# A change to a kernel

A Trainium2 kernel in raw Bass. Each change is traced through the code before it is run; then its result is given, and at the end why.

## The inputs

From the reference program:

~~~python
D_MODEL = 1024
BATCH = 1
SEQ = 256
DEPTH = 2
GRID_W = 64
CTX_LEN = 256
HEAD_DIM = 64
MIX_WIDTH = D_MODEL
A_HEADS = 6
A_KV = 2
A_WINDOW = 128
A_BLOCK = 128
B_HEADS = 4
B_KV = 2
B_BLOCK = 128
C_HEADS = 6
NA_KH = 8
NA_KW = 16
D_FF = 2816
ROPE_THETA = 10000.0
EPS = 1e-6
N_MOD = 9
NEG = -1e30
KV_WIDTHS = (A_KV, A_KV, B_KV, B_KV, C_HEADS, C_HEADS)
W_IN_COLS = MIX_WIDTH + sum(KV_WIDTHS) * HEAD_DIM
DEPTH_2 = 1
RWKV_HEADS = 8
RWKV_HEAD_DIM = 64
RWKV_DIM = RWKV_HEADS * RWKV_HEAD_DIM
RWKV_W_LORA = 64
RWKV_A_LORA = 64
RWKV_G_LORA = 128
RWKV_GN_EPS = 64e-5
MLA_HEADS = 8
MLA_Q_LORA = 256
MLA_KV_LORA = 128
MLA_NOPE_DIM = 64
MLA_ROPE_DIM = 32
MLA_V_DIM = 64
MLA_DIM = MLA_HEADS * MLA_V_DIM
ROPE_BASE = 10000.0
DIFF_HEADS = 4
DIFF_QK_DIM = 64
DIFF_V_DIM = 2 * DIFF_QK_DIM
DIFF_DIM = DIFF_HEADS * DIFF_V_DIM
REL_BUCKETS = 32
REL_MAX_DISTANCE = 128
CONV_WIDTH = 3
N_BRANCHES = 3
Q_BLOCK = 128
NORM_EPS = 1e-6
MLA_COLS = MLA_Q_LORA + MLA_KV_LORA + MLA_ROPE_DIM
def setup_inputs(seed=0):
    out = dict(first_inputs(seed))
    for name, value in second_inputs(seed + 1).items():
        if name != "x":
            out[name + "_2"] = value
    return out
def setup_inputs(seed=0):
    import zlib
    import numpy as np
    out = dict(_drawn_inputs(seed))
    spreads = {}
    factors = {'norm_ffn1': 8.0,
     'norm_mix': 8.0,
     'q_norm_glob': 8.0,
     'k_norm_glob': 8.0,
     'sink_win': 8.0,
     'rpb_nbr': 8.0,
     'norm_ffn2': 8.0,
     'b_gate_2': 2.699,
     'rwkv_w2_2': 38.654,
     'rwkv_a0_2': 5.447,
     'rwkv_k_k_2': 22.506,
     'rwkv_k_a_2': 3.374,
     'rwkv_ln_w_2': 16.006,
     'rwkv_ln_b_2': 36.051,
     'mla_q_norm_2': 8.0,
     'mla_kv_norm_2': 7.249,
     'diff_subln_2': 12.447,
     'ffn_conv_b_2': 13.861,
     'norm_ffn_2': 5.307}
    for name, (base, spread) in spreads.items():
        noise = np.random.default_rng([zlib.crc32(name.encode()), seed]).standard_normal(out[name].shape)
        drawn = base * np.exp(spread * noise) if base else spread * noise
        out[name] = jnp.asarray(drawn.astype(out[name].dtype))
    for name, factor in factors.items():
        out[name] = (out[name] * factor).astype(out[name].dtype)
    return out
~~~

## The kernel

This version passes the check below. Parts that the changes do not touch are left out, as marked.

~~~python
import numpy as np
import concourse.bass as bass
from concourse import mybir
from concourse.alu_op_type import AluOpType as ALU
F32 = mybir.dt.float32
F32R = mybir.dt.float32r
I32 = mybir.dt.int32
ACT = mybir.ActivationFunctionType
AX = mybir.AxisListType
P = 128
D = 1024
KC = D // P
S = 256
# ... lines 14 to 30 left out
MH = 8
MN, MR = 64, 32
# ... lines 33 to 38 left out
MLA_SCALE = (MN + MR) ** -0.5
# ... lines 40 to 111 left out
def const_columns():
# ... lines 113 to 124 left out
    c.add("rope_sign", 1)
# ... lines 126 to 137 left out
def constants():
# ... lines 139 to 175 left out
    put("rope_sign", np.where(p % 32 < 16, -1.0, 1.0)[:, None])
# ... lines 177 to 215 left out
def panel_array(name, inp):
# ... lines 217 to 253 left out
    if kind == "mla_in":
        cq = pairs(tiles(w2[:, rw:rw + 256]))
        kr = [rw + 384 + i for i in range(32)]
        swapped = kr[16:] + kr[:16]
        return np.concatenate([cq, pairs(tiles(w2, [rw + 256 + i for i in range(128)]
# ... lines 259 to 274 left out
def lay_out(inp):
# ... lines 276 to 314 left out
    uq = np.asarray(inp["mla_w_uq_2"][0]).reshape(2, P, MH, MN + MR).transpose(1, 0, 2, 3)
    half = MR // 2
    uq = np.concatenate([uq, uq[..., MN + half:], uq[..., MN:MN + half]], 3)
    ukv = np.asarray(inp["mla_w_ukv_2"][0]).reshape(P, MH, 2, MN).transpose(0, 2, 1, 3)
    small = np.concatenate([
        uq.reshape(P, -1), ukv.reshape(P, -1),
# ... lines 321 to 333 left out
SM_UQ, SM_UKV = 0, 2 * MH * P
SM_WA = SM_UKV + 2 * MH * MN
# ... lines 336 to 340 left out
    def after(self, *marks):
        for m in marks:
            if m is None:
                continue
            if isinstance(m, list):
                self.after(*m)
                continue
            sem, value = m
            if self.seen.get(sem.name, 0) < value:
                self.q.wait_ge(sem, value)
                self.seen[sem.name] = value
    def do(self, instruction):
        self.n += 1
        instruction.then_inc(self.sem, 1)
        return (self.sem, self.n)
# ... lines 356 to 370 left out
class Stream:
# ... lines 372 to 381 left out
        self.slot, self.there, self.before = {}, {}, {}
# ... lines 383 to 400 left out
        before = self.before[kind][n.base]
# ... lines 402 to 416 left out
        before = None
# ... lines 418 to 444 left out
    def split(self, ph, j):
# ... lines 446 to 451 left out
        a.activation(self.hi[to][:, 0:n], raw[:, 0:n], ACT.Copy).then_inc(self.s_hi, 1)
# ... lines 453 to 455 left out
    def split_piece(self, ph, k, piece):
# ... lines 457 to 460 left out
        if piece == 0:
# ... lines 462 to 464 left out
            self.first_half = a.do(a.q.activation(self.hi[to][:, cols], self.raw[slot][:, cols], ACT.Copy))
        elif piece == 2:
            a.q.activation(self.hi[to][:, cols], self.raw[slot][:, cols], ACT.Copy).then_inc(self.s_hi, 1)
# ... lines 468 to 479 left out
    def split_hi(self, ph, k, i):
# ... lines 481 to 486 left out
        r = a.q.activation(self.hi[to][:, cols], self.raw[slot][:, cols], ACT.Copy)
# ... lines 488 to 505 left out
        after = PHASES[k + 1] if k + 1 < len(PHASES) else None
# ... lines 507 to 577 left out
def build(nc, ins, out):
    class e:
        pass
    e.T = Engine(nc, nc.tensor, "pe_done")
# ... lines 582 to 618 left out
    def cst(name, width=P, k=0):
        o = CC.at[name] + k
        if o >= CC.kept:
            return tables[0][:, o - tables[1]:o - tables[1] + width]
        return const[:, o:o + width]
# ... lines 624 to 668 left out
        for hh in range(6):
# ... lines 670 to 872 left out
    def norm(streams, coeff, then, twice=False, rd=None):
# ... lines 874 to 919 left out
        def wide_hi(g, par, marks):
# ... lines 921 to 926 left out
            return [act.do(act.q.activation(wide(to_hi, g), by_two(sil[par][:, :]), ACT.Copy))]
# ... lines 928 to 932 left out
        before = None
# ... lines 934 to 985 left out
    def finish_hidden(n, dst, sq0):
        def finish(m, par, G):
            k = Count(sq0 + m.base, m.step, m.reg)
            act.q.wait_ge(st.s_ev, G.plus(1))
            act.q.activation(dst[0][:, at(m), 0:n], prod[par][:, 0:n], ACT.Copy).then_inc(s_hh, 1)
# ... lines 991 to 1040 left out
    def residual(m, bank, n, gate, off=0):
# ... lines 1042 to 1092 left out
        for hh in range(DH):
# ... lines 1094 to 1113 left out
    for l in range(L1):
# ... lines 1115 to 1235 left out
        def tile_out(kind, c, n, j, bank, done):
            def evacuate():
                act.after(done)
                if kind == "v":
                    r = act.do(act.q.activation(v_feat[:, :], bank[:, :], ACT.Copy))
                elif (kind, c) in squares:
                    gain, t = ("q_gain", qT) if kind == "q" else ("k_gain", kT)
                    act.do(act.q.activation(squares[kind, c][:, 0:n], bank[:, 0:n], ACT.Square))
                    r = act.do(act.q.activation(t[:, c, 0:n], bank[:, 0:n], ACT.Copy, scale=vcol((gain, l))))
                elif kind == "q":
                    r = act.do(act.q.activation(qT[:, c, 0:n], bank[:, 0:n], ACT.Copy, scale=HD ** -0.5))
                else:
                    r = act.do(act.q.activation(kT[:, c, :], bank[:, :], ACT.Copy))
# ... lines 1249 to 1252 left out
        def v_turn(c):
# ... lines 1254 to 1260 left out
            def evacuate():
                act.after(done)
                prepared["v", c] = bank_free[j] = act.do(act.q.activation(
                    vt[:, :, c * P:(c + 1) * P], bank[:, :].rearrange("p (t c) -> p t c", t=4), ACT.Copy))
# ... lines 1265 to 1471 left out
        copied = [None]
        def transposes(i, s):
# ... lines 1474 to 1476 left out
            pe.after(m["norm"], copied[0])
# ... lines 1478 to 1489 left out
            copied[0] = act.do(act.q.activation(dst, src, ACT.Copy))
            m["copied"] = copied[0]
        def values(i):
# ... lines 1493 to 1498 left out
            pe.after(prepared["v", kc], marks[i]["copied"], quads_done.get(quad - 1))
# ... lines 1500 to 1505 left out
        def split_y(i):
# ... lines 1507 to 1511 left out
            hi = act.do(act.q.activation(y_hi[:, c, col], banks[5][:, 0:S], ACT.Copy))
# ... lines 1513 to 1563 left out
    for engine in (pe, act, dve):
# ... lines 1565 to 1613 left out
    trig = place("trig", [P, 2, S], trig_at)
# ... lines 1615 to 1628 left out
    cq, ckv = gates_at(12, 2), gates_at(14, 1)[:, 0, :]
    rp = slice(64, 96)
    krr = gates_at(15, 2)
# ... lines 1632 to 1647 left out
            for kc in range(2 * q, 2 * q + 2):
                pe.after(ready[kc])
                for b in range(2):
                    r = three(side_target(0, b), tile_of(slot, b * KC + kc), chunk_of(u_one, kc, 0, S), kc == 0, kc == KC - 1)
        for kc in range(4 * (q % 2), 4 * (q % 2) + 4) if n else ():
            if name == "diff_in" and k >= 4:
                w = (whi[slot][:, kc * 256:(kc + 1) * 256], wlo[slot][:, kc * 256:(kc + 1) * 256])
                r = three(side_target(n, b), chunk_of(u_one, kc, b * P, b * P + P), w, kc == 0, kc == KC - 1)
            else:
                r = three(side_target(n, b), tile_of(slot, b * KC + kc), chunk_of(u_one, kc, 0, S), kc == 0, kc == KC - 1)
        if q == 3:
            r.then_inc(st.s_pe, 1)
    def side_evac(n):
        name, k = side_list[n]
        act.q.wait_ge(st.s_pe, PHASE[name].first + k + 1)
        if name == "rwkv_in":
            for b in range(2):
                c = RWKV_ORDER[2 * k + b]
                buf = shift[(2 * k + b) % 4]
                act.after(mixed.get(RWKV_ORDER[2 * k + b - 4]) if k >= 2 else None)
                copied = act.do(act.q.activation(buf[:, 1:S + 1], side_target(n, b), ACT.Copy))
                r = act.q.activation(mix[:, c, :], side_target(n, b), ACT.Copy, scale=rest_mu[:, c:c + 1])
                if b == 0:
                    scaled = act.do(r)
                    dve.after(copied, scaled)
                else:
                    r.then_inc(s_side, 1)
                    dve.after(copied, (s_side, n + 1))
                mixed[c] = dve.do(dve.q.scalar_tensor_tensor(out=mix[:, c, :], in0=buf[:, 0:S], scalar=vcol("mu", c),
                                                             in1=mix[:, c, :], op0=ALU.mult, op1=ALU.add))
            return
        if name == "diff_in":
            if k >= 4:
                r = act.q.activation(gates_at(2 * k, 2),
                                     banks[6 + n % 2][:, :].rearrange("p (t c) -> p t c", t=2), ACT.Copy)
            else:
                dst, c = (qd, 2 * k) if k < 2 else (kd, 2 * k - 4)
                for b in range(2):
                    r = act.q.activation(dst[:, c + b, :], side_target(n, b), ACT.Copy,
                                         scale=HD ** -0.5 if k < 2 else 1.0)
        elif name == "mla_in" and k == 0:
            for b in range(2):
                r = act.q.activation(cq[:, b, :], side_target(n, b), ACT.Copy)
        elif name == "mla_in":
            act.q.activation(ckv[:, :], side_target(n, 0), ACT.Copy)
            for x in range(2):
                r = act.q.activation(krr[rp, x, :], side_target(n, 1)[64 + 32 * x:96 + 32 * x, :], ACT.Copy)
        else:
            for b in range(2):
                c = 2 * GATE_ORDER[k] + b
                act.after(gates_free[c])
                r = act.q.activation(gates_at(c, 1)[:, 0, :], side_target(n, b), ACT.Identity, bias=vcol("b_gate_2", c))
        r.then_inc(s_side, 1)
    def side_panels():
        for n in range(len(side_list)):
            for q in range(4):
                side_quarter(n, q)
                if q == 0 and n >= 1:
                    side_flush(n)
                name, k = side_list[n + 1] if n + 1 < len(side_list) else ("branch", 0)
                if n < 16:
                    if q == 0 and n > 0:
                        st.split(PHASE[name], Count(k))
                else:
                    for piece in ((0,), (1, 2), (3,), ())[q]:
                        st.split_piece(PHASE[name], k, piece)
                yield
        side_flush(len(side_list))
    def side_flush(n):
        if side_at[0] < n:
            side_evac(n - 1)
            side_at[0] = n
    side = side_panels()
    def dense(quarters):
        for _ in range(quarters):
            next(side, None)
            side_quarters[0] += 1
    def side_done(name, k):
        n = side_list.index((name, k))
        assert side_at[0] > n, (name, k)
# ... lines 1728 to 1733 stand in the diff
        z = dve.do(dve.q.tensor_copy(ang, prow[rp, :]))
        dve.after(z)
        z = dve.do(dve.q.tensor_scalar(ang, ang, cst("inv_freq", 1)[rp], None, ALU.mult))
        dve.after(z)
        z = dve.do(dve.q.tensor_scalar(turns, ang, float(np.float32(1 / (2 * np.pi))), ROUND, ALU.mult, ALU.add))
        dve.after(z)
        z = dve.do(dve.q.tensor_scalar(turns, turns, ROUND, None, ALU.subtract))
        yield
        for part_of_turn in TWO_PI:
            dve.after(z)
            z = dve.do(dve.q.scalar_tensor_tensor(out=ang, in0=turns, scalar=-part_of_turn, in1=ang, op0=ALU.mult, op1=ALU.add))
        dve.after(z)
        pi = float(np.nextafter(np.float32(np.pi), np.float32(0)))
        z = dve.do(dve.q.tensor_scalar(ang, ang, pi, -pi, ALU.min, ALU.max))
        dve.after(z)
        z = dve.do(dve.q.scalar_tensor_tensor(out=cos_t, in0=ang, scalar=-1.0, in1=ang, op0=ALU.mult, op1=ALU.min))
        dve.after(z)
        yield dve.do(dve.q.tensor_scalar(cos_t, cos_t, float(np.pi / 2), None, ALU.add))
    for i in range(4):
        dense(2)
        x2 = scaled_rows("norm_final", [], range(2 * i, 2 * i + 2))
    dense(1)
    act.after(mixed[12], mixed[13])
    m1 = act.do(act.q.activation(mix[:, 13, :], mix[:, 13, :], ACT.Sigmoid))
    m0 = act.do(act.q.activation(mix[0:64, 12, :], mix[0:64, 12, :], ACT.Tanh))
    dense(2)
    pe.after(m0, mixed[12], wag_ready, (s_side, 1), x2[-1])
    for c in range(4):
        z = pe.q.matmul(banks[c][:, 0:S], wag[0:64, c * P:(c + 1) * P], mix[0:64, 12, :], start=True, stop=True)
    zdone = pe.do(z)
    for c in range(4):
        z = pe.q.matmul(banks[4 + c // 2][:, (c % 2) * S:(c % 2 + 1) * S], wag[64:128, c * P:(c + 1) * P], mix[64:128, 12, :], start=True, stop=True)
    adone = pe.do(z)
    act.after(zdone)
    for c in range(4):
        sg = act.do(act.q.activation(dec[:, c, :], banks[c][:, 0:S], ACT.Sigmoid, bias=vcol("w0", c)))
    dve.after(sg)
    z0 = dve.do(dve.q.memset(W1[:, 0, :], 1.0))
    z1 = dve.do(dve.q.memset(Pb[:, :, :, 0:1], 1.0))
    dve.after(z0)
    for c in range(4):
        for k in range(NCH):
            scanned = dve.do(dve.q.tensor_tensor_scan(Pb[:, c, k, 1:CH + 1], W1[:, 0, :], dec[:, c, k * CH:(k + 1) * CH],
                                                      0.0, ALU.mult, ALU.add))
    act.after(adone)
    for c in range(4):
        ag = act.do(act.q.activation(aa[:, c, :], banks[4 + c // 2][:, (c % 2) * S:(c % 2 + 1) * S],
                                       ACT.Sigmoid, bias=vcol("a0", c)))
    dense(2)
    pe.after(sg, m1)
    for c in range(4):
        z = pe.q.matmul(banks[c][:, 0:S], wag[:, 512 + c * P:512 + (c + 1) * P], mix[:, 13, :], start=True, stop=True)
    gdone = pe.do(z)
    act.after(gdone)
    for c in range(4):
        gg_done = act.do(act.q.activation(gg[:, c, :], banks[c][:, 0:S], ACT.Copy))
    dve.after(*[mixed[c] for c in range(4, 8)])
    for c in range(4):
        kk0 = dve.do(dve.q.tensor_scalar(kk[:, c, :], K_[:, c, :], vcol("k_k", c), None, ALU.mult))
    dve.after(ag)
    for c in range(4):
        t = dve.do(dve.q.tensor_scalar(bonus[:, c, :], aa[:, c, :], -1.0, vcol("k_a", c), ALU.add, ALU.mult))
    dve.after(t)
    kp = dve.do(dve.q.scalar_tensor_tensor(out=flat4(K_), in0=flat4(bonus[:, :, :]), scalar=1.0, in1=flat4(K_),
                                           op0=ALU.add, op1=ALU.mult))
    act.after(scanned, z1)
    passed = Pb[:, :, :, 1:CH + 1].rearrange("p c k t -> p (c k) t")
    grown = act.do(act.q.activation(dec[:, :, :].rearrange("p c (k t) -> p (c k) t", k=NCH), passed, ACT.Exp,
                                    scale=float(np.exp(-0.5))))
    act.after(grown)
    faded = act.do(act.q.activation(passed, passed, ACT.Exp, scale=-float(np.exp(-0.5))))
    lv = vcol("lambda", 0, 4 * HD).rearrange("p (a b d) -> p a b d", a=2, b=2)
    t = dve.do(dve.q.tensor_tensor(lamt[:, :].rearrange("p (a d) -> p a d", a=2), lv[:, :, 0, :], lv[:, :, 1, :], ALU.mult))
    dve.after(t)
    lam_sums = dve.do(dve.q.tensor_reduce(out=lam[:, 0:2], in_=lamt[:, :].rearrange("p (a d) -> p a d", a=2), axis=AX.X,
                                          op=ALU.add))
    act.after(kk0)
    sqk = act.do(act.q.activation(flat4(vT[:, :, :]), flat4(kk[:, :, :]), ACT.Square))
    act.after(lam_sums)
    lam_exp = act.do(act.q.activation(lam[:, 0:2], lam[:, 0:2], ACT.Exp))
# ... lines 1814 to 1914 left out
                    z = pe.q.matmul(banks[at_bank[c]][halves[hp], k * 2 * CH:(k + 1) * 2 * CH], part(src, c + off, k, hp),
                                    AR[halves[hp], c, k, :, :].rearrange("p a t -> p (a t)"), start=True, stop=True)
            z = pe.do(z)
            dve.after(z, tab2_ready)
            dve.after(gdone, *[mixed[x] for x in range(14)])
            mn_done = dve.do(dve.q.tensor_tensor(CP[i][:, c, :, :, :].rearrange("p k a t -> p k (a t)"),
                                                 banks[at_bank[c]][:, :].rearrange("p (k n) -> p k n", k=NCH),
                                                 mask, ALU.mult))
            masked_products.append(mn_done)
    dve.after(lam_exp)
    t = dve.do(dve.q.tensor_tensor(lam[:, 2:3], lam[:, 1:2], lam[:, 0:1], ALU.subtract))
    dve.after(t)
    lam_ready = dve.do(dve.q.tensor_scalar(lam[:, 3:4], lam[:, 2:3], -LAMBDA_INIT, None, ALU.add))
    betaT, kapT = kk, R
    id64 = [cst("ident")[halves[hp], 64 * hp:64 * hp + 64] for hp in range(2)]
    dense(1)
    pe.after(mn_done, tab2_ready)
    for i, (src, dst) in enumerate(((aa[:, :, :], betaT[:, :, :]), (K_, kapT), (V_, vT[:, :, :]))):
        z = both(lambda c, k, hp: pe.q.matmul(bank16(2 * i, c, k, hp), src[halves[hp], c, k * CH:(k + 1) * CH], id64[hp],
                                              start=True, stop=True))
        act.after(z, mn_done)
        for j in range(2):
            trd = act.do(act.q.activation(flat4(dst)[:, 512 * j:512 * j + 512], banks[2 * i + j][:, :], ACT.Copy))
    Tm, Xm, Mm = aa, dec, V_
    dve.after(trd)
    ident_rows = cst("ident64", CH).rearrange("p (o n) -> p o n", o=1).to_broadcast([P, 16, CH])
    def v16(t):
        return t.rearrange("p c (k t) -> p (c k) t", k=NCH)
    MabT = CP[0][:, :, :, 0, :].rearrange("p c k t -> p (c k) t")
    def masked(n):
        lev = cst("level", CH, n * CH).rearrange("p (o n) -> p o n", o=1).to_broadcast([P, 16, CH])
        return dve.do(dve.q.tensor_tensor(v16(Mm), MabT, lev, ALU.mult))
    def products(first_bank, left, right):
        for c in range(4):
            for k in range(NCH):
                for hp in range(2):
                    z = pe.q.matmul(bank16(first_bank, c, k, hp), part(left, c, k, hp), right(c, k, hp), start=True, stop=True)
        return pe.do(z)
    mask_done = masked(0)
    dve.after(mask_done)
    e1 = dve.do(dve.q.tensor_tensor(v16(TT[:, :, :]), ident_rows, v16(Mm), ALU.subtract))
    dense(2)
    pe.after(mask_done, trd)
    mt = products(4, Mm, lambda c, k, hp: cst("ident64", CH)[halves[hp], :])
    dve.after(mt, e1)
    mask_done = masked(1)
    for j in range(2):
        rows8 = cst("ident64", CH).rearrange("p (o n) -> p o n", o=1).to_broadcast([P, 8, CH])
        level_added = dve.do(dve.q.tensor_tensor(v16(Tm[:, :, :])[:, 8 * j:8 * j + 8, :], rows8,
                                                 banks[4 + j][:, :].rearrange("p (x t) -> p x t", t=CH), ALU.subtract))
    dense(2)
    pe.after(e1)
    for n in range(1, 6):
        final = n == 5
        pe.after(mask_done, level_added)
        mt = products(0, Mm, lambda c, kk_, hp: part(Tm, c, kk_, hp))
        act.after(mt)
        act.do(act.q.activation(flat4(Xm[:, :, :])[:, 0:512], banks[0][:, :], ACT.Copy))
        mt_copied = act.do(act.q.activation(flat4(Xm[:, :, :])[:, 512:1024], banks[1][:, :], ACT.Copy))
        if not final:
            dve.after(mt)
            mask_done = masked(n + 1)
        dense(1)
        pe.after(mt_copied)
        if not final:
            products(2, TT, lambda c, kk_, hp: part(Xm, c, kk_, hp))
        tmt = products(4, Xm, lambda c, kk_, hp: part(TT, c, kk_, hp))
        dve.after(tmt)
        for t_, first_bank in ((Tm, 2), (TT, 4))[final:]:
            for j in range(2):
                cols = slice(512 * j, 512 * j + 512)
                level_added = dve.do(dve.q.tensor_tensor(flat4(t_[:, :, :])[:, cols], flat4(t_[:, :, :])[:, cols],
                                                         banks[first_bank + j][:, :], ALU.subtract))
        if n == 1:
            turn_angles = angles()
            next(turn_angles)
        elif n == 2:
            angles_ready = next(turn_angles)
        elif n == 3:
            act.after(angles_ready)
# ... lines 1995 to 2000 stand in the diff
    YT = K_
    smalls_at = common_at + 8192
    smalls = place("uq_ukv", [P, SM_WA], smalls_at)
    assert smalls_at + 4 * SM_WA <= smalls_at + 14336
    s_small = nc.alloc_semaphore("uq_ukv_loaded")
    pool.after(tmt, mt_copied, level_added)
    pool.q.dma_start(smalls[:, :], ins["small"][:, 0:SM_WA]).then_inc(s_small, 16)
    sm_ready = (s_small, 16)
    rest_of_map(map_ready, (2, 3))
    dve.after(level_added)
    state = dve.do(dve.q.memset(St[:, :, :], 0.0))
    pe.after(level_added, state)
    act.after(level_added)
    def heads(fn):
        for c in range(4):
            for hp in range(2):
                r = fn(c, hp)
        return pe.do(r)
    def col4(b, c, hp):
        return banks[b][halves[hp], c * CH:(c + 1) * CH]
    latent_spread = place("latent_spread", [P, 4, P], smalls_at + 12288)
    latent_squares = [sil[1][:, 0:S], sil[1][:, S:2 * S], sil[0][:, S:2 * S]]
    latent_done = {}
    def latent_norm():
        act.after(side_done("mla_in", 0), side_done("mla_in", 1))
        for i in range(2):
            act.do(act.q.activation(latent_squares[i], cq[:, i, :], ACT.Square))
        sq = act.do(act.q.activation(latent_squares[2], ckv[:, :], ACT.Square))
        yield
        pe.after(sq)
        for t in range(2):
            for i in range(2):
                pe.q.matmul(banks[4][:, t:t + 1], latent_squares[i][:, t * P:(t + 1) * P], cst("ones", 1), start=(i == 0), stop=(i == 1))
        for t in range(2):
            z = pe.q.matmul(banks[4][:, 2 + t:3 + t], latent_squares[2][:, t * P:(t + 1) * P], cst("ones", 1), start=True, stop=True)
        z = pe.do(z)
        act.after(z)
        act.do(act.q.activation(latent_roots[:, 0:2], banks[4][:, 0:2], ACT.Sqrt, bias=cst("eps", 1), scale=1.0 / (2 * P)))
        z = act.do(act.q.activation(latent_roots[:, 2:4], banks[4][:, 2:4], ACT.Sqrt, bias=cst("eps", 1), scale=1.0 / P))
        dve.after(z)
        z = dve.do(dve.q.reciprocal(latent_roots[:, 0:4], latent_roots[:, 0:4]))
        dve.after(z, side_done("mla_in", 1), trig_ready)
        for i in range(4):
            spread_done = dve.do(dve.q.tensor_scalar(latent_spread[:, i, :], cst("ident"), latent_roots[:, i:i + 1], None, ALU.mult))
        yield
        pe.after(spread_done)
        z = pe.do(pe.q.matmul(banks[5][:, :], cst("ones"), latent_spread[:, :, :].rearrange("p a b -> p (a b)"), start=True, stop=True))
        z1 = dve.do(dve.q.tensor_tensor(krr[rp, 0, :], krr[rp, 0, :], cos_t, ALU.mult))
        z2 = dve.do(dve.q.tensor_tensor(krr[rp, 1, :], krr[rp, 1, :], sin_t, ALU.mult))
        dve.after(z)
        for i in range(2):
            dve.do(dve.q.scalar_tensor_tensor(out=cq[:, i, :], in0=cq[:, i, :], scalar=query_gain[:, i:i + 1],
                                              in1=banks[5][:, 0:S], op0=ALU.mult, op1=ALU.mult))
        latent_done["latents"] = dve.do(dve.q.scalar_tensor_tensor(
            out=ckv[:, :], in0=ckv[:, :], scalar=vcol("mla_kv_norm"), in1=banks[5][:, S:2 * S], op0=ALU.mult, op1=ALU.mult))
        latent_done["turned"] = z2
        yield
    latent = latent_norm()
    ycopied = None
    for k in range(NCH):
        def w1(c, hp):
            pe.q.matmul(col4(0, c, hp), CP[1][halves[hp], c, k, 0, :], part(vT, c, k, hp), start=True, stop=False)
            return pe.q.matmul(col4(0, c, hp), AR[halves[hp], c, k, 0, :], St[halves[hp], c, :], start=False, stop=True)
        z = heads(w1)
        act.after(z)
        z = act.do(act.q.activation(W1[:, :, :].rearrange("p c t -> p (c t)"), banks[0][:, 0:256], ACT.Copy, scale=-1.0))
        dense(1)
        pe.after(z)
        z = heads(lambda c, hp: pe.q.matmul(col4(1, c, hp), part(TT, c, k, hp), W1[halves[hp], c, :], start=True, stop=True))
        act.after(z)
        ud = act.do(act.q.activation(U[:, :, :].rearrange("p c t -> p (c t)"), banks[1][:, 0:256], ACT.Copy))
        dense(1)
        pe.after(ud)
        def new_state(c, hp):
            pe.q.matmul(col4(3, c, hp), part(betaT, c, k, hp), U[halves[hp], c, :], start=True, stop=False)
            return pe.q.matmul(col4(3, c, hp), kapT[halves[hp], c, k * CH:(k + 1) * CH], part(vT, c, k, hp),
                               start=False, stop=True)
        ns = heads(new_state)
        pe.after(ycopied)
        def outputs(c, hp):
# ... lines 2081 to 2093 left out
        ycopied = act.do(act.q.activation(YT[:, :, k * CH:(k + 1) * CH],
                                          banks[2][:, 0:256].rearrange("p (c t) -> p c t", c=4), ACT.Copy))
# ... lines 2096 to 2104 left out
    def split_to(hi, lo, src, *marks):
        act.after(*marks)
        z = act.do(act.q.activation(hi, src, ACT.Copy))
# ... lines 2108 to 2157 left out
    Q = place("mla_q", [P, MH, S], q_at)
    K2 = place("mla_k", [P, MH, S], q_at + 8192)
    vm = place("mla_v", [P, 2, 512], CP_at - 4096)
    assert q_at + 16384 <= CP_at - 4096 and attn_at + 16384 + 3072 + 2048 <= trig_at
    def causal_attention(name, units, score, prepare, n_maps, pv, stat, free, probs, probs_t, twin, before):
# ... lines 2163 to 2207 left out
        def transposes(i):
            qt = units[i][-1]
            pe.after(mk[i]["norm"], turned_free.get("copied"))
            for t in range(qt + 1):
                r = pe.q.transpose(banks[0][:, t * P:(t + 1) * P], probs[i % N_PROBS][:, 0, t * P:(t + 1) * P], cst("ident"))
            mk[i]["transposed"] = pe.do(r)
            pair = i // 2
            act.after(mk[i]["transposed"], mk[2 * (pair - 2) + 1]["pv"] if pair >= 2 else None)
            mk[i]["copied"] = turned_free["copied"] = act.do(act.q.activation(
                probs_t[pair % 2][:, 0:qt + 1, qt * P:(qt + 1) * P],
                banks[0][:, 0:(qt + 1) * P].rearrange("p (t q) -> p t q", t=qt + 1), ACT.Copy))
        def values(i):
            if units[i][-1] == 0:
                return
            pair = i // 2
            bank = banks[1][:, 0:S]
            pe.after(mk[i]["copied"], mk[i - 1]["copied"], turned_free.get("read"))
            r = pv(units[i], probs_t[pair % 2], bank)
            mk[i]["pv"] = pe.do(r)
            if name == "diff":
                for t in range(2):
                    gates_free[8 + 2 * (pair // 2) + t] = mk[i]["pv"]
            free[pair] = turned_free["read"] = finish_head(name, units[i], bank, mk[i]["pv"])
        scores(0)
        for i in range(len(units) + 3):
            if n_maps == 1 and i + 1 < len(units):
                scores(i + 1)
            if i < len(units):
                exponentials(i)
            if 1 <= i <= len(units):
                normalise(i - 1)
            if 2 <= i < len(units) + 2:
                transposes(i - 2)
            if i >= 3:
                values(i - 3)
            yield
            if n_maps == 2 and i + 1 < len(units):
                scores(i + 1)
    turned_free = {"copied": rwkv_out["centred"], "read": rwkv_out["centred"]}
    def finish_head(name, uu, bank, mark):
        if name == "diff":
            act.after(mark)
            return act.do(act.q.activation(diff_out[:, uu[0], :], bank[:, 0:S], ACT.Copy))
        hh = uu[0]
        rows_ = halves[hh % 2]
        dve.after(mark, rwkv_out["done"])
        t = dve.do(dve.q.tensor_copy(o_hi[1][rows_, hh // 2, :], bank[rows_, 0:S]))
        dve.after(t)
        return dve.do(dve.q.tensor_tensor(o_lo[1][rows_, hh // 2, :], bank[rows_, 0:S],
                                          o_hi[1][rows_, hh // 2, :].bitcast(F32), ALU.subtract))
    def diff_score(uu, m, bank):
        hh, qt = uu
        return pe.q.matmul(bank[:, 0:(qt + 1) * P], qd[halves[m], hh, qt * P:(qt + 1) * P],
                           kd[halves[m], hh, 0:(qt + 1) * P], start=True, stop=True)
    def diff_prepare(uu, m, bank):
        hh, qt = uu
        w = (qt + 1) * P
        dve.after(rel_ready[hh])
        return dve.do(dve.q.tensor_tensor(bank[:, 0:w], bank[:, 0:w], rel[:, hh, qt * P:qt * P + w], ALU.add))
    def diff_pv(uu, pt, bank):
        hh, _ = uu
        pe.q.matmul(bank[:, 0:S], vd(0, hh), pt[:, 0, :], start=True, stop=False)
        return pe.q.matmul(bank[:, P:S], vd(1, hh), pt[:, 1, P:S], start=False, stop=True)
    uq = smalls[:, SM_UQ:SM_UKV].rearrange("p (k h c) -> p k h c", k=2, h=MH)
    ukv = smalls[:, SM_UKV:SM_WA].rearrange("p (x n) -> p x n", x=2)
    mla_ready = {}
    def mla_inputs():
        dve.after(rwkv_out["done"], latent_done["turned"])
        kr_done = dve.do(dve.q.tensor_tensor(
            K2[rp, :, :], krr[rp, 0:1, :].to_broadcast([32, MH, S]), krr[rp, 1:2, :].to_broadcast([32, MH, S]), ALU.add))
        pe.after(latent_done["latents"], sm_ready, rwkv_out["spread_read"])
        act.after(rwkv_out["done"])
        for t in range(2):
            z = pe.q.matmul(banks[2 + t][:, :], ckv[:, t * P:(t + 1) * P], ukv[:, 1, :], start=True, stop=True)
        z = pe.do(z)
        act.after(z)
        for t in range(2):
            mla_ready["v"] = act.do(act.q.activation(vm[:, t, :], banks[2 + t][:, :], ACT.Copy))
        yield
        qfree = [mla_ready["v"], mla_ready["v"]]
        dve.after(kr_done)
        for hh in range(MH):
# ... lines 2290 to 2308 stand in the diff
    def diff_norm():
        act.after(*heads_done, mla_ready["all"])
        dve.after(*heads_done, mla_ready["all"])
        t = act.do(act.q.activation(diff_squares[:, :, :], diff_out[:, :, :], ACT.Square))
        gain = dve.do(dve.q.tensor_scalar(lam[:, 0:1], vcol("subln"), 1.0 - LAMBDA_INIT, None, ALU.mult))
        yield
        pe.after(mla_ready["all"])
        z = token_sums(diff_squares, t, banks[2], cst("ones", 1))
        act.after(z)
        z = act.do(act.q.activation(roots[:, 0:8], banks[2][:, 0:8], ACT.Sqrt, bias=cst("sub_eps", 1), scale=1.0 / P))
        dve.after(z)
        z = dve.do(dve.q.reciprocal(roots[:, 0:8], roots[:, 0:8]))
        rows = diff_squares[:, :, :].rearrange("p c (t f) -> p (c t) f", f=P)
        dve.after(z)
        z = dve.do(dve.q.tensor_copy(rows, roots[:, 0:8].rearrange("p (a o) -> p a o", o=1).to_broadcast([P, 8, P])))
        yield
        z = feature_spread(rows, z, 2)
        dve.after(z, gain)
        for i in range(2):
            t = dve.do(dve.q.scalar_tensor_tensor(out=diff_out[:, 2 * i:2 * i + 2, :], in0=diff_out[:, 2 * i:2 * i + 2, :],
                                                  scalar=lam[:, 0:1], in1=banks[2 + i][:, :].rearrange("p (c t) -> p c t", c=2),
                                                  op0=ALU.mult, op1=ALU.mult))
        yield
        rwkv_out["diff"] = split_to(o_hi[2][:, :, :], o_lo[2][:, :, :], diff_out[:, :, :], t)
        yield
    def mla_score(uu, m, bank):
        hh, qt = uu
        pe.after(mla_ready[hh], mla_ready["v"])
        return pe.q.matmul(bank[:, 0:(qt + 1) * P], Q[0:96, hh, qt * P:(qt + 1) * P], K2[0:96, hh, 0:(qt + 1) * P],
                           start=True, stop=True)
    def mla_prepare(uu, m, bank):
        hh, qt = uu
        return dve.do(dve.q.tensor_tensor(bank[:, qt * P:(qt + 1) * P], bank[:, qt * P:(qt + 1) * P], cst("causal"), ALU.add))
    def mla_pv(uu, pt, bank):
        hh, _ = uu
        rows_ = halves[hh % 2]
        pe.q.matmul(bank[rows_, 0:S], vm[:, 0, hh * HD:(hh + 1) * HD], pt[:, 0, :], start=True, stop=False)
        return pe.q.matmul(bank[rows_, P:S], vm[:, 1, hh * HD:(hh + 1) * HD], pt[:, 1, P:S], start=False, stop=True)
    diff_free, mla_free, last_of = {}, {}, {}
    pe.after(side_done("diff_in", 5), latent_done["latents"], scan_over)
    dve.after(lam_ready, scan_over)
    act.after(scan_over)
    diff_units = [(hh, qt) for hh in range(DH) for qt in range(2)]
    diff_heads = causal_attention("diff", diff_units, diff_score, diff_prepare, 2, diff_pv, diff_stat, diff_free,
                                  diff_probs, diff_probs_t, last_of, {})
    builder = None
    for i in range(len(diff_units)):
        next(diff_heads)
        if i == 0:
            dense(2)
        if builder is None:
            if next(epilogue, "over") == "over":
                builder = mla_inputs()
        if builder is not None:
            next(builder, None)
        dense(1 + i % 2 + (i == 1))
    mla_units = [(hh, qt) for hh in range(MH) for qt in range(2)]
    mla_heads = causal_attention("mla", mla_units, mla_score, mla_prepare, 1, mla_pv, mla_stat, mla_free,
                                 mla_probs, mla_probs_t, {}, last_of)
    tail = None
    for i in range(len(mla_units) + 3):
        next(mla_heads, None)
        next(diff_heads, None)
        if i == 3:
            heads_done = list(diff_free.values())
        if tail is None and next(builder, "over") == "over" and i >= 3:
            gates_free.update({c: mla_ready["all"] for c in range(12, 17)})
            tail = diff_norm()
        if tail is not None:
            next(tail, None)
        dense(1 if i < 3 else 2)
    dense(4 * len(side_list))
    assert tail is not None and next(tail, None) is None and "diff" in rwkv_out
    mla_ends = [list(mla_free.values())]
    pe.after(rwkv_out["done"], rwkv_out["diff"], last_of["exp"], (s_side, len(side_list)))
    act.after((s_side, len(side_list)))
    s_br = nc.alloc_semaphore("branch_merged")
    def branch_multiply(par, part, slot):
        for b in (0, 2, 1):
            if b == 1 and mla_ends:
# ... lines 2389 to 2447 left out
    def up_evac(m, par, G, done):
# ... lines 2449 to 2452 left out
        for b in range(2):
            act.q.activation(cu[par][:, b, 2:S + 2], banks[2 * par + b][:, 0:S], ACT.Copy)
# ... lines 2455 to 2474 left out
    def up_hidden(m, par):
        k = Count(h0 + m.base, m.step, m.reg)
        act.q.wait_ge(s_cp, m.plus(1))
        act.q.activation(hid2[0][:, at(m), :], prod[par][:, 0:S], ACT.Copy).then_inc(s_hh, 1)
# ... lines 2479 to 2504 left out
        add_square(at(m), S, count=Count(q0 + m.base, m.step, m.reg))
# ... lines 2506 to 2527 left out
~~~

## The check

Each version is built for the chip and then run in the instruction-level simulator with its race detector on. The run must end, and the outputs must be finite and agree with the reference within bounds. A version can fail by a data race, a semaphore race, a deadlock, NaN or inf, wrong values, a read of memory that it has not written, or a refusal by the build. The simulator fills memory that was never written with NaN and refuses most reads of bytes that still belong to an earlier tile.

## Change 1, to the kernel above

~~~diff
--- before.py
+++ after.py
@@ -1728,6 +1728,7 @@
         return (s_side, n + 1)
     R, K_, V_ = mix[:, 0:4, :], mix[:, 4:8, :], mix[:, 8:12, :]
     cos_t, sin_t = [trig[rp, i, :] for i in range(2)]
+    swapped_sin = trig[96:128, 1, :]
     turns, ang = cos_t, sin_t
     def angles():
         dve.after(pr_ready)
@@ -1995,6 +1996,8 @@
             trig_done = [act.do(act.q.activation(cos_t, cos_t, ACT.Sin)), act.do(act.q.activation(sin_t, ang, ACT.Sin))]
         elif n == 4:
             dve.after(*trig_done)
+            trig_copied = dve.do(dve.q.tensor_scalar(swapped_sin, sin_t, cst("rope_sign", 1)[rp], None, ALU.mult))
+            dve.after(trig_copied)
             trig_ready = dve.do(dve.q.tensor_scalar(sin_t, sin_t, cst("rope_sign", 1)[rp], None, ALU.mult))
             dve.do(dve.q.tensor_scalar(query_gain[:, :], vcol("mla_q_norm", 0, 2), MLA_SCALE, None, ALU.mult))
         dense(2)
@@ -2290,19 +2293,22 @@
             bank = banks[2 + hh % 2]
             pe.after(qfree[hh % 2])
             for i in range(2):
-                pe.q.matmul(bank[0:96, 0:S], uq[:, i, hh, 0:96], cq[:, i, :], start=(i == 0), stop=(i == 1))
-            for i in range(2):
-                pe.q.matmul(bank[rp, S:2 * S], uq[:, i, hh, 96:128], cq[:, i, :], start=(i == 0), stop=(i == 1))
-            zq = pe.do(pe.q.matmul(bank[0:64, S:2 * S], ukv[:, 0, hh * MN:(hh + 1) * MN], ckv[:, :], start=True, stop=True))
+                zq = pe.q.matmul(bank[:, 0:S], uq[:, i, hh, :], cq[:, i, :], start=(i == 0), stop=(i == 1))
+            if hh % 2 == 0:
+                zq = pe.q.matmul(bank[:, S:2 * S], ukv[:, 0, hh * MN:(hh + 2) * MN], ckv[:, :], start=True, stop=True)
+            zq = pe.do(zq)
             act.after(zq)
-            act.do(act.q.activation(Q[0:64, hh, :], bank[0:64, 0:S], ACT.Copy))
-            a2 = act.do(act.q.activation(K2[0:64, hh, :], bank[0:64, S:2 * S], ACT.Copy))
+            copied = act.do(act.q.activation(Q[0:64, hh, :], bank[0:64, 0:S], ACT.Copy))
+            if hh % 2 == 0:
+                for x in range(2):
+                    copied = keys_copied = act.do(act.q.activation(K2[0:64, hh + x, :], bank[64 * x:64 * x + 64, S:2 * S], ACT.Copy))
             dve.after(zq, mla_ready.get(hh - 2))
             d1 = dve.do(dve.q.tensor_tensor(Q[rp, hh, :], bank[rp, 0:S], cos_t, ALU.mult))
-            d2 = dve.do(dve.q.tensor_tensor(krr[rp, hh % 2, :], bank[rp, S:2 * S], sin_t, ALU.mult))
+            d2 = dve.do(dve.q.tensor_tensor(krr[rp, hh % 2, :], bank[96:128, 0:S], swapped_sin, ALU.mult))
             dve.after(d1, d2)
             d3 = dve.do(dve.q.tensor_tensor(Q[rp, hh, :], Q[rp, hh, :], krr[rp, hh % 2, :], ALU.add))
-            mla_ready[hh] = qfree[hh % 2] = [a2, d3]
+            qfree[hh % 2] = [copied, d3]
+            mla_ready[hh] = [copied, keys_copied, d3]
             yield
         mla_ready["all"] = [zq] + qfree
     diff_squares = place("diff_squares", [P, DH, S], smalls_at + 4096)
~~~

### Trace

1. The hunks, in order.
 - Hunk 1 names `swapped_sin = trig[96:128, 1, :]`, rows of `trig` beside `sin_t` (rows 64:96).
 - Hunk 2 adds, at n == 4, a DVE `tensor_scalar` from `sin_t` into `swapped_sin` with `rope_sign`, then a wait on it before the in-place signing of `sin_t`.
 - Hunk 3 changes the MLA head loop. The query matmul is 128 columns wide into `bank[:, 0:S]`. The key matmul runs on even hh for two heads into `bank[:, S:2S]`. ACT makes one Q copy, plus two K2 copies on even hh. `d2` reads `bank[96:128, 0:S]` and `swapped_sin`. `qfree` and `mla_ready` are rebuilt. Banks are `banks[2 + hh % 2]`.

2. Sine table: is the copied value the signed sine, signed once? `dve.after(*trig_done)` waits for both ACT `Sin` writes. `trig_copied` then reads the unsigned `sin_t` and multiplies by `rope_sign[64:96]`. `dve.after(trig_copied)` stands before the in-place multiply, so the in-place write cannot overtake the read. Both tables hold sign × sine. The input and pointer scalar both start at 64 and the output at 96, which are quadrant starts. There is one SBUF tensor input.

3. Are rows 96:128 of `trig` available? `place("trig", [P, 2, S], trig_at)` covers all 128 partitions. The printed assertion keeps `attn_at + 16384 + 3072 + 2048 <= trig_at`, so the attention buffers it counts end below the table. The first writes to `trig`, in `angles`, come at n == 1, before this write at n == 4. Any other tenant of those bytes is in omitted lines. No printed line puts one there.

4. Weights and columns. `lay_out` builds uq per head as 64 + 32 + 16 + 16 = 128 columns: nope, rope, then the second rope half, then the first. `uq[:, i, hh, :]` therefore puts nope in rows 0:64, rope in 64:96 and swapped rope in 96:128 of `bank[:, 0:S]`. The old code sent columns 96:128 to `bank[rp, S:2S]`, which carries the same numbers. Row 96+j is multiplied by `swapped_sin` row 96+j, a copy of signed sine row 64+j, so the product is unchanged. SBUF and PSUM inputs both start at 96, the output `krr[rp, hh % 2]` at 64. Only one tensor input is in PSUM, so the operand rule for VectorE holds.

5. Keys. `ukv` is (x, h, n) flattened, so `hh*MN:(hh+2)*MN` is 128 columns: head hh goes to rows 0:64 and head hh+1 to rows 64:128. For hh = 0 columns 0:128 are read, for hh = 6 columns 384:512, the end of the 512-wide block. The copy with x = 1 moves `bank[64:128, S:2S]` to `K2[0:64, hh+1, :]`. Moving ACT data across partitions already occurs in `krr[rp, x, :]` read from `side_target(n, 1)[96:128, :]`.

6. Accumulation bits. By the Trainium skill's PSUM page, a start clears bits over the whole bank in the written quadrants, not data. The i = 0, 1 query pair is finished before the key matmul starts, so no open group is cut. The queue completes matmuls in order, so `pe.do(zq)` on the last one covers all three. On odd hh it covers the i == 1 matmul. No matmul addresses more than 256 of the bank's 512 columns.

7. Marks, by hand.
 - hh = 0: bank 2 is gated by `mla_ready["v"]`. ACT copies Q0, K0, K1. `copied` and `keys_copied` are both K1's mark. `qfree[0] = [K1, d3]`.
 - hh = 1: bank 3, no key matmul. ACT copies Q1. `mla_ready[1]` holds Q1's mark, the K1 mark from hh = 0 and d3, so head 1's score is ordered behind its keys.
 - hh = 2: PE waits for `qfree[0]`, whose K1 mark follows every ACT read of bank 2 and whose d3 follows d1 and d2. K2[2] and K2[3] are written and bank 2 is free to be overwritten.
 - hh = 6 writes K6 and K7. hh = 7 uses bank 3, and `mla_ready["all"]` takes the last zq with both `qfree` lists, which hold K7's mark and d3 of heads 6 and 7.
 
 Nested lists are unpacked by `after`. `mla_ready.get(hh - 2)` is None for hh < 2 and is skipped. The rewrite of `krr[rp, hh % 2]` waits for the d3 of hh - 2, and for `kr_done` at the start. No wait points at an increment that comes later, so no cycle appears.

8. Early writes to K2. Head hh+1 is now written one trip sooner. `act.after(rwkv_out["done"])` precedes every copy, and rows 0:64 are disjoint from the rows 64:96 that `kr_done` wrote. The early head therefore has the same guard as head 0.

9. Bank sharing between ACT and DVE. Formerly ACT read quadrants 0 and 1 while DVE read quadrant 2. Now, on even hh, ACT's x = 1 copy reads `bank[64:128, S:2S]`, quadrants 2 and 3, while DVE's d1 reads `bank[64:96, 0:S]` and d2 reads `bank[96:128, 0:S]`. Is there an order? `act.after(zq)` and `dve.after(zq, mla_ready.get(hh - 2))` give none between them. ACT runs two copies first. By the skill's cycle table each takes about (172 + 256)/1.2 ≈ 357 ns, so x = 1 starts near 715 ns. d1 and d2 take about (120 + 256)/0.96 ≈ 392 ns each, ending near 785 ns. An overlap in quadrant 3 is possible. The PSUM page calls a read beside a read on one bank × quadrant a collision on silicon.

10. What does that mean for this check? Both sides only read, and in disjoint columns, so no byte has an unordered writer and values do not depend on order. The Trainium skill describes the silicon collision, not whether the simulator's detector counts two reads. This place stays open and is the main risk. Every conflict involving a write is closed: PE's rewrite of the bank waits for `qfree`, which covers both readers.

11. Weighing. Values, shapes, partition starts, accumulation bits and readiness marks all agree. The riskiest new access is the x = 1 read of `bank[64:128, S:2S]` beside d1 and d2. Its overwrite is closed by `qfree[hh % 2] = [copied, d3]`, but its overlap with DVE reads is closed by no line. Should the detector count reads against reads per bank and quadrant, the failure would be a bank conflict. Otherwise the version should run clean. The forecast leans to a pass, with that reservation.

Verdict before the run: it passes the check (chance of passing: 62 in 100).

### Result

The version failed with a data race.

~~~text
PsumBankConflict: PSUM bank conflict (core 0): DVE READ(bank1) and the earlier Activation READ(bank1) both use PSUM bank 2, partitions 64-95, and nothing orders them: the earlier instruction is Activation instruction #1046 and engine DVE is only synchronized with Activation instructions through #1039.
Prior Instruction I-14374 : ACT Activation out=[dt.float32@mla_k_14059_set+256:[[2048, 64], [1, 256]]] in=[dt.float32@bank1_set+65792:[[1024, 64], [1, 256]], 0, 1, 0] func=ActivationFunctionType.Copy  update:S[act_done]++1
Current Instruction I-14376 : DVE TensorTensor wait:S[pe_done]>=314 out=[dt.float32@mla_q_14058_set+131072:[[2048, 32], [1, 256]]] in=[dt.float32@bank1_set+65536:[[1024, 32], [1, 256]], dt.float32@trig_11484_set+32768:[[512, 32], [1, 256]]] op=AluOpType.mult  update:S[dve_done]++1
~~~

## Trying a fix

Step 9 found this fault. At hh = 0, Activation #1046 is the x = 1 copy, reading `bank[64:128, S:2 * S]` into `K2[0:64, 1, :]`. DVE's `d1` reads partitions 64-95 of bank 2 but is synchronized only through #1039. DVE must wait for `keys_copied`.

~~~diff
--- before.py
+++ after.py
@@ -2303,5 +2303,5 @@
                 for x in range(2):
                     copied = keys_copied = act.do(act.q.activation(K2[0:64, hh + x, :], bank[64 * x:64 * x + 64, S:2 * S], ACT.Copy))
-            dve.after(zq, mla_ready.get(hh - 2))
+            dve.after(zq, keys_copied, mla_ready.get(hh - 2))
             d1 = dve.do(dve.q.tensor_tensor(Q[rp, hh, :], bank[rp, 0:S], cos_t, ALU.mult))
             d2 = dve.do(dve.q.tensor_tensor(krr[rp, hh % 2, :], bank[96:128, 0:S], swapped_sin, ALU.mult))
~~~

On even heads `d1` and `d2` now follow both key copies, which closes quadrants 2 and 3. On odd heads the mark is already seen, and ACT and DVE read different quadrants. The next use of the bank waits for `qfree`. The copies need `zq` and marks issued earlier, never `d1`, so no cycle arises. What remains is a fault after hh = 0 that the first one hid, in code that the marks appear to cover. Chance of passing: 89 in 100.

The patched version passed the check.

The pass confirms that ordering DVE behind `keys_copied` cures the conflict; the patched version was not run on a chip. It gives up overlap between ACT's copies and d1 or d2 on even heads. "DVE must wait for `keys_copied`" is too strong: ACT's x = 1 copy could wait for d2 instead.

## Why change 1 failed

The Trainium skill's PSUM page counts a ScalarE read against a VectorE read in one bank × quadrant as a collision, even at disjoint columns. Before the change the head loop's ACT copies stayed in rows 0:64 and DVE in 64:96, so no order was needed. On a chip, overlapping reads would give status 1004 and mostly wrong read data.

The trace in hindsight. Step 9 found the unordered pair and cited the collision rule, but step 10 weighed it down: "Both sides only read, and in disjoint columns, so no byte has an unordered writer and values do not depend on order." The PSUM page says that colliding reads mostly return wrong data and that disjoint columns still collide, so values can depend on timing. How the check counts two reads was not printed, yet the page's rule and the missing wait should have turned the forecast towards failure.

Step 9 also confined the possible overlap to quadrant 3, from estimated durations. The reported pair is in quadrant 2, with d1, because the message goes by missing synchronization and not by estimated times. Those times rest on formulas for single instructions and order nothing, so they could not exclude d1. By the code, d2 had the same missing order against the x = 1 copy in quadrant 3, though the message does not name it.

Step 7's marks protected the later overwrite of the bank, which is a different matter from ordering its two readers.

To carry over. When a change widens a PSUM evacuation to more partitions or moves it between ScalarE and VectorE, list each engine's accesses by bank and 32-partition quadrant, and require an order between engines for every shared one, even for two reads of disjoint columns.
